# A change to a kernel

A Trainium2 kernel in Tile for eight cores. Each change is traced through the code before it is run; then its result is given, and at the end why.

## The reference

~~~python
import math
import jax, jax.numpy as jnp
from jax import lax
import numpy as np
D_MODEL = 2048
BATCH = 1
SEQ = 512
DEPTH = 1
HEAD_DIM = 64
N_Q_HEADS = 16
N_KV_HEADS = 2
Q_PER_KV = N_Q_HEADS // N_KV_HEADS
ATTN_WIDTH = N_Q_HEADS * HEAD_DIM
KV_WIDTH = N_KV_HEADS * HEAD_DIM
WINDOW = 128
BLOCK = 128
ROPE_THETA = 10000.0
CONV_WIDTH = D_MODEL - ATTN_WIDTH
CONV_GROUPS = CONV_WIDTH // HEAD_DIM
SHORT_CONV_K = 3
MIX_WIDTH = ATTN_WIDTH + CONV_WIDTH
IN_WIDTH = ATTN_WIDTH + 2 * KV_WIDTH + 3 * CONV_WIDTH
D_FF = 5632
FFN_CONV_K = 3
LN_EPS = 1e-5
DEEPNORM_ALPHA = (2 * DEPTH) ** 0.25
DEEPNORM_BETA = (8 * DEPTH) ** -0.25
NEG_INF = -1e30
kernel_name = "hymba_swa_sink_shortconv_convffn_deepnorm"
def layer_norm(x, g, b):
    xf = x.astype(jnp.float32)
    mu = jnp.mean(xf, axis=-1, keepdims=True)
    var = jnp.mean(jnp.square(xf - mu), axis=-1, keepdims=True)
    y = (xf - mu) * lax.rsqrt(var + LN_EPS) * g.astype(jnp.float32) + b.astype(jnp.float32)
    return y.astype(x.dtype)
def causal_depthwise_conv(x, w):
    k = w.shape[0]
    return lax.conv_general_dilated(
        x, w[:, None, :].astype(x.dtype), window_strides=(1,), padding=[(k - 1, 0)],
        dimension_numbers=("NWC", "WIO", "NWC"), feature_group_count=x.shape[-1])
def rope(x, positions):
    half = HEAD_DIM // 2
    inv_freq = ROPE_THETA ** (-jnp.arange(half, dtype=jnp.float32) / half)
    ang = positions.astype(jnp.float32)[:, None] * inv_freq[None, :]
    cos = jnp.cos(ang)[None, :, None, :]
    sin = jnp.sin(ang)[None, :, None, :]
    xf = x.astype(jnp.float32)
    x1, x2 = xf[..., :half], xf[..., half:]
    out = jnp.concatenate([x1 * cos - x2 * sin, x2 * cos + x1 * sin], axis=-1)
    return out.astype(x.dtype)
def sliding_window_gqa(q, k, v, sinks):
    b, s = q.shape[0], q.shape[1]
    n = s // BLOCK
    qb = q.reshape(b, n, BLOCK, N_KV_HEADS, Q_PER_KV, HEAD_DIM)
    def band(t):
        tb = t.reshape(b, n, BLOCK, N_KV_HEADS, HEAD_DIM)
        prev = jnp.pad(tb, ((0, 0), (1, 0), (0, 0), (0, 0), (0, 0)))[:, :-1]
        return jnp.concatenate([prev, tb], axis=2)
    kb, vb = band(k), band(v)
    scores = jnp.einsum("bnqkgd,bnskd->bnkgqs", qb.astype(jnp.float32),
                        kb.astype(jnp.float32)) * (HEAD_DIM ** -0.5)
    qi = jnp.arange(BLOCK)[:, None]
    kj = jnp.arange(2 * BLOCK)[None, :]
    diff = BLOCK + qi - kj
    kpos = (jnp.arange(n)[:, None, None] - 1) * BLOCK + kj[None]
    valid = (diff >= 0) & (diff < WINDOW) & (kpos >= 0)
    scores = jnp.where(valid[None, :, None, None], scores, NEG_INF)
    sink = jnp.broadcast_to(
        sinks.astype(jnp.float32).reshape(1, 1, N_KV_HEADS, Q_PER_KV, 1, 1),
        scores.shape[:-1] + (1,))
    probs = jax.nn.softmax(jnp.concatenate([scores, sink], axis=-1), axis=-1)[..., :-1]
    out = jnp.einsum("bnkgqs,bnskd->bnqkgd", probs.astype(v.dtype), vb)
    return out.reshape(b, s, ATTN_WIDTH)
def setup_float32(seed: int = 0) -> dict:
    key = jax.random.key(0)
    ks = jax.random.split(key, 12)
    f32 = jnp.float32
    x = jax.random.normal(ks[0], (BATCH, SEQ, D_MODEL), f32)
    w_in = jax.random.normal(ks[1], (DEPTH, D_MODEL, IN_WIDTH), f32) * D_MODEL ** -0.5
    attn_sinks = jax.random.normal(ks[2], (DEPTH, N_Q_HEADS), f32) * 0.5
    short_conv_w = jax.random.normal(ks[3], (DEPTH, SHORT_CONV_K, CONV_WIDTH), f32) * SHORT_CONV_K ** -0.5
    w_out = jax.random.normal(ks[4], (DEPTH, MIX_WIDTH, D_MODEL), f32) * (MIX_WIDTH ** -0.5 * DEEPNORM_BETA)
    ln1_g = 1.0 + 0.02 * jax.random.normal(ks[5], (DEPTH, D_MODEL), f32)
    ln1_b = 0.02 * jax.random.normal(ks[6], (DEPTH, D_MODEL), f32)
    ffn_w_up = jax.random.normal(ks[7], (DEPTH, D_MODEL, 2 * D_FF), f32) * D_MODEL ** -0.5
    ffn_conv_w = jax.random.normal(ks[8], (DEPTH, FFN_CONV_K, 2 * D_FF), f32) * FFN_CONV_K ** -0.5
    ffn_w_down = jax.random.normal(ks[9], (DEPTH, D_FF, D_MODEL), f32) * (D_FF ** -0.5 * DEEPNORM_BETA)
    ln2_g = 1.0 + 0.02 * jax.random.normal(ks[10], (DEPTH, D_MODEL), f32)
    ln2_b = 0.02 * jax.random.normal(ks[11], (DEPTH, D_MODEL), f32)
    return {"x": x, "w_in": w_in, "attn_sinks": attn_sinks, "short_conv_w": short_conv_w,
            "w_out": w_out, "ln1_g": ln1_g, "ln1_b": ln1_b, "ffn_w_up": ffn_w_up,
            "ffn_conv_w": ffn_conv_w, "ffn_w_down": ffn_w_down, "ln2_g": ln2_g, "ln2_b": ln2_b}
def reference_float32(x, w_in, attn_sinks, short_conv_w, w_out, ln1_g, ln1_b,
              ffn_w_up, ffn_conv_w, ffn_w_down, ln2_g, ln2_b):
    b, s = x.shape[0], x.shape[1]
    positions = jnp.arange(s)
    split_pts = [ATTN_WIDTH,
                 ATTN_WIDTH + KV_WIDTH,
                 ATTN_WIDTH + 2 * KV_WIDTH,
                 ATTN_WIDTH + 2 * KV_WIDTH + CONV_WIDTH,
                 ATTN_WIDTH + 2 * KV_WIDTH + 2 * CONV_WIDTH]
    for l in range(DEPTH):
        proj = jnp.einsum("bsd,de->bse", x, w_in[l])
        q, k, v, gate_b, gate_c, h = jnp.split(proj, split_pts, axis=-1)
        q = rope(q.reshape(b, s, N_Q_HEADS, HEAD_DIM), positions)
        k = rope(k.reshape(b, s, N_KV_HEADS, HEAD_DIM), positions)
        v = v.reshape(b, s, N_KV_HEADS, HEAD_DIM)
        attn = sliding_window_gqa(q, k, v, attn_sinks[l])
        conv = gate_b * causal_depthwise_conv(gate_c * h, short_conv_w[l])
        mix = jnp.concatenate([attn, conv], axis=-1)
        y = jnp.einsum("bsm,md->bsd", mix, w_out[l])
        x = layer_norm(DEEPNORM_ALPHA * x + y, ln1_g[l], ln1_b[l])
        u = jnp.einsum("bsd,df->bsf", x, ffn_w_up[l])
        u = causal_depthwise_conv(u, ffn_conv_w[l])
        a, g = jnp.split(u, 2, axis=-1)
        y = jnp.einsum("bsf,fd->bsd", jax.nn.silu(a) * g, ffn_w_down[l])
        x = layer_norm(DEEPNORM_ALPHA * x + y, ln2_g[l], ln2_b[l])
    return x
_drawn_inputs = setup_float32
def setup_float32(seed=0):
    import zlib
    import numpy as np
    out = dict(_drawn_inputs(seed))
    spreads = {}
    factors = {'attn_sinks': 22.813, 'ln2_g': 8.208, 'ln2_b': 8.33}
    for name, (base, spread) in spreads.items():
        noise = np.random.default_rng([zlib.crc32(name.encode()), seed]).standard_normal(out[name].shape)
        drawn = base * np.exp(spread * noise) if base else spread * noise
        out[name] = __import__('jax').numpy.asarray(drawn.astype(out[name].dtype))
    for name, factor in factors.items():
        out[name] = (out[name] * factor).astype(out[name].dtype)
    return out
def setup_inputs():
    return {k: jnp.asarray(v).astype(jnp.bfloat16) for k, v in setup_float32(0).items()}
def reference(**inputs):
    out = reference_float32(**{k: v.astype(jnp.float32) for k, v in inputs.items()})
    return jax.tree.map(lambda v: v.astype(jnp.bfloat16), out)
~~~

## The kernel

This version passes the check below. Lines that stand in the diff are not repeated here, as marked.

~~~python
import numpy as np
import ml_dtypes
from concourse import bass, mybir
BF = mybir.dt.bfloat16
F32 = mybir.dt.float32
OP = mybir.AluOpType
AF = mybir.ActivationFunctionType
ALL = ("core_a", "core_b", "hbm")
ALPHA = 2.0 ** 0.25
EPS = 1e-5
NEG = -1e30
H = 256
def input_shard_spec():
    return {
        "w_out": (None, None, ALL),
        "ffn_w_down": (None, None, ALL),
        "short_conv_w": (None, None, ALL),
        "attn_sinks": (None, ALL),
    }
def _constants():
    mats = np.zeros((128, 4, 128), np.float32)
    mats[:, 0, :] = np.eye(128)
    for b in (0, 64):
        for i in range(32):
            mats[b + 32 + i, 1, b + i] = -1.0
            mats[b + i, 1, b + 32 + i] = 1.0
    for i in range(64):
        mats[i, 2, i] = 1.0
        mats[i, 2, 64 + i] = 1.0
    for b in (0, 64):
        for i in range(32):
            mats[32 + i, 3, b + i] = -1.0
            mats[i, 3, b + 32 + i] = 1.0
    inv = 10000.0 ** (-np.arange(32, dtype=np.float64) / 32)
    ang = np.arange(512, dtype=np.float64)[None, :] * inv[:, None]
    trig = np.stack([np.tile(np.cos(ang), (4, 1)), np.tile(np.sin(ang), (4, 1))], 1)
    return mats.astype(ml_dtypes.bfloat16), trig.astype(np.float32).astype(ml_dtypes.bfloat16)
def kernel(tc, ins, outs):
    nc = tc.nc
    PE, V, A, G, SP = nc.tensor, nc.vector, nc.scalar, nc.gpsimd, nc.sync
    x, w_in, w_up, w_dn = ins["x"], ins["w_in"], ins["ffn_w_up"], ins["ffn_w_down"]
    cw = ins["ffn_conv_w"]
    out = outs[0]
    mats_np, trig_np = _constants()
    mats_d = nc.inline_tensor(mats_np, name="c_mats")
    trig_d = nc.inline_tensor(trig_np, name="c_trig")
    from contextlib import ExitStack
    with ExitStack() as es:
        pp = es.enter_context(tc.sbuf_pool(name="pp", bufs=1))
        wp = es.enter_context(tc.sbuf_pool(name="wp", bufs=1))
        tp = es.enter_context(tc.sbuf_pool(name="tp", bufs=2))
        ps = es.enter_context(tc.psum_pool(name="ps", bufs=8))
        KB = 1024
        def bank(shape, dt, name):
            return ps.tile(shape, dt, tag="b", name=name)
        xin = wp.tile([128, 4, 2048], BF, name="xin", offset=0)
        xT = wp.tile([128, 16, 512], BF, name="xT", offset=16 * KB)
        wi = [wp.tile([128, 16, 128], BF, name=f"wi{i}", offset=(32 + 4 * i) * KB) for i in range(5)]
        HW = H + 2
        hR = [[wp.tile([128, 8, HW], BF, name=f"hR{h}{j}", offset=52 * KB + (2 * h + j) * 4160) for j in range(2)] for h in range(2)]
        mR = [pp.tile([128, 8 * 130], F32, name=f"mR{i}") for i in range(4)]
        mRv = [[mR[h * 2 + p][:].bitcast(BF)[:, 0 : 8 * H].rearrange("p (r f) -> p r f", r=8) for p in range(2)] for h in range(2)]
# ... lines 63 to 72 stand in the diff
        wo = pp.tile([128, 16, 256], BF, name="wo")
        wuA = [pp.tile([128, 16, 256], BF, name=f"wuA{s}") for s in range(2)]
        KB0 = 9
# ... lines 76 to 82 stand in the diff
        sinkb = pp.tile([128, 2], BF, name="sinkb")
        kr = pp.tile([128, 640], BF, name="kr")
        vtok = pp.tile([128, 4, 64], BF, name="vtok")
        chs = pp.tile([128, 514], BF, name="chs")
        ones = pp.tile([128, 128], BF, name="ones")
        mhalf = pp.tile([128, 2], F32, name="mhalf")
        stc = pp.tile([128, 11, 2], F32, name="stc")
        pid = SP.partition_id()
# ... lines 91 to 104 stand in the diff
        SP.dma_start(out=xin[:, 0, :], in_=x[0, 0:128, :])
        SP.dma_start(out=xin[:, 1, :], in_=x[0, 128:256, :])
        def load_wi(i, cols):
            o = 0
            for c0, n in cols:
                SP.dma_start(out=wi[i][:, :, o : o + n], in_=w_in[0, :, bass.ds(c0, n)].rearrange("(k p) f -> p k f", p=128))
                o += n
        load_wi(0, [((pid // 4) * 64 + 1024, 64), ((pid // 4) * 64 + 1152, 64)])
        SP.dma_start(out=xin[:, 2, :], in_=x[0, 256:384, :])
# ... lines 114 to 132 stand in the diff
        for q in range(2):
            for s in range(2):
                pace(wuA[s][:, q * 8 : q * 8 + 8, :], w_up[0, q * 1024 : q * 1024 + 1024, bass.ds(pid * 704 + 5632 * s, 256)].rearrange("(k p) f -> p k f", p=128))
        def load_wuB(t, k0, ka, kb):
            for s in range(2):
# ... lines 138 to 143 stand in the diff
        V.memset(chs[:, 0:2], 0.0)
        G.memset(mask[:], 0.0)
# ... lines 146 to 152 stand in the diff
        def gather(dst, src, acq):
            s = cc.sems[sem_i[0]]
            sem_i[0] += 1
            inc = cc.remote_dma_broadcast_einops(dst, src, remote_sem=s, repeat="R p f -> S p R f")
            cc.wait_inc(s, 16, acquire=[acq])
        def copy_to(eng, o, i):
            if eng is A:
                A.activation(o, i, AF.Copy)
            else:
                V.tensor_copy(o, i)
        def tr_block(tb):
            for g in range(2):
                t = bank([128, 8, 128], BF, f"xt{tb}{g}")
                for j in range(8):
                    kb = g * 8 + j
                    PE.transpose(t[:, j, :], xin[:, tb, kb * 128 : (kb + 1) * 128], ident)
                copy_to((V, A)[g], xT[:, g * 8 : g * 8 + 8, tb * 128 : (tb + 1) * 128], t[:])
        def proj(i, h):
            t = bank([128, H], F32, f"pj{i}{h}")
            for k in range(16):
                PE.matmul(t[:], wi[i][:, k, :], xT[:, k, h * H : (h + 1) * H], start=(k == 0), stop=(k == 15))
            return t
        def cosv(h):
# ... lines 176 to 184 stand in the diff
            vt = bank([128, 2, 128], BF, f"vt{h}")
            for b in range(2):
                PE.transpose(vt[:, b, :], kvb[:, b * 128 : (b + 1) * 128], ident)
            A.activation(vtok[:, 2 * h : 2 * h + 2, :], vt[:, :, 64:128], AF.Copy)
            t1 = tp.tile([128, H], BF, tag="t1")
            t2 = tp.tile([128, H], BF, tag="t2")
# ... lines 191 to 199 stand in the diff
            t2 = tp.tile([128, H], BF, tag="t2")
            qr = tp.tile([128, H], BF, tag="qr")
            V.tensor_tensor(t1[:], qb[:], cosv(h), op=OP.mult)
            V.tensor_tensor(t2[:], qd[:], sinv(h), op=OP.mult)
            V.tensor_tensor(qr[:], t1[:], t2[:], op=OP.add)
            return qr
        def scores(h, qr):
            ss = wp.tile([128, 2, 2, 256], F32, name=f"ss{h}", offset=4 * KB * h)
            mx = tp.tile([128, 4], F32, tag="mx")
            for hd in range(2):
                sp = bank([128, 2, 256], F32, f"sp{h}{hd}")
                for b in range(2):
                    PE.matmul(sp[:, b, :], qr[hd * 64 : hd * 64 + 64, b * 128 : (b + 1) * 128],
                              kr[hd * 64 : hd * 64 + 64, (2 * h + b) * 128 : (2 * h + b) * 128 + 256], start=True, stop=True)
                for b in range(2):
                    V.tensor_tensor_reduce(out=ss[:, hd, b, :], in0=sp[:, b, :], in1=mask[:, h + b if h == 0 else 1, :],
                                           scale=1.0, scalar=sink[:, hd : hd + 1], op0=OP.add, op1=OP.max,
                                           accum_out=mx[:, hd * 2 + b : hd * 2 + b + 1])
            ng = tp.tile([128, 4], F32, tag="ng")
            V.tensor_scalar(ng[:], mx[:], -1.0, None, op0=OP.mult)
            ek = tp.tile([128, 4], F32, tag="ek")
# ... lines 221 to 230 stand in the diff
            V.reciprocal(rc[:], dn[:])
            for u in range(4):
                V.tensor_scalar(pu[:, u, :], pu[:, u, :], rc[:, u : u + 1], None, op0=OP.mult)
            return pu
        def ptr(h, pn):
            pT = wp.tile([128, 8, 128], BF, name=f"pT{h}", offset=(12 + 2 * h) * KB)
            t = bank([128, 8, 128], BF, f"pt{h}")
            for u in range(4):
                for kb in range(2):
                    PE.transpose(t[:, u * 2 + kb, :], pn[:, u, kb * 128 : (kb + 1) * 128], ident)
            V.tensor_copy(pT[:, 0:4, :], t[:, 0:4, :])
            A.activation(pT[:, 4:8, :], t[:, 4:8, :], AF.Copy)
            return pT
        def pv(h, pT):
            o = bank([128, H], F32, f"pv{h}")
            for hd in range(2):
                for b in range(2):
                    kbs = [kb for kb in range(2) if 2 * h + b - 1 + kb >= 0]
                    for kb in kbs:
                        PE.matmul(o[hd * 64 : hd * 64 + 64, b * 128 : (b + 1) * 128], vtok[:, 2 * h + b - 1 + kb, :],
                                  pT[:, (hd * 2 + b) * 2 + kb, :], start=(kb == kbs[0]), stop=(kb == kbs[-1]))
            ma = tp.tile([128, H], BF, tag="ma")
            A.activation(ma[:], o[:], AF.Copy)
            gather(mRv[h][0], ma[:], mR[2 * h][:])
        def conv_c(h, t):
            cb = tp.tile([128, H], BF, tag="cb")
            A.activation(cb[:], t[:], AF.Copy)
            return cb
        def conv_h(h, t, cb):
            b0 = h * H
            V.tensor_tensor(chs[:, 2 + b0 : 2 + b0 + H], t[:], cb[:], op=OP.mult)
# ... lines 262 to 270 stand in the diff
            V.tensor_tensor(mc[:], t[:], y3[:], op=OP.mult)
            gather(mRv[h][1], mc[:], mR[2 * h + 1][:])
        tr_block(0)
        tr_block(1)
# ... lines 275 to 316 stand in the diff
        wd = wp.tile([128, 44, 256], BF, name="wd", offset=16 * KB)
        us = [wp.tile([128, 516], BF, name=f"us{c}", offset=16 * KB + 44 * 512 + c * 1056) for c in range(11)]
        x1o = wp.tile([128, 2, 512], BF, name="x1o", offset=50 * KB)
        for c in range(11):
            V.memset(us[c][:, 0:2], 0.0)
        for r in range(8):
            pace(wd[:, r * 5 : r * 5 + 5, :], w_dn[0, r * 704 : r * 704 + 640, :].rearrange("(j p) f -> p j f", p=128))
        wdv = w_dn[0, :, :].rearrange("(i e q) f -> e q i f", i=4, e=2)
        for e in range(2):
            pace(wd[e * 64 : e * 64 + 64, 40:44, :], wdv[e, 640:704, :, :])
        def oproj(h, j):
            t = bank([128, H], F32, f"op{h}{j}")
            for k in range(16):
                PE.matmul(t[:], wo[:, k, j * 128 : (j + 1) * 128], mRv[h][k // 8][:, k % 8, :], start=(k == 0), stop=(k == 15))
            hg = tp.tile([128, H], BF, tag="ma")
            V.scalar_tensor_tensor(hg[:], t[:], gown[:, j : j + 1], xoG[:, j, h * H : (h + 1) * H], op0=OP.mult, op1=OP.add)
            gather(hR[h][j][:, :, 0:H], hg[:], hR[h][j][:])
            hb = tp.tile([128, H], BF, tag=f"hb{j}")
            V.tensor_tensor(hb[:], xoT[:, j, h * H : (h + 1) * H], t[:], op=OP.add)
            sq = tp.tile([128, H], BF, tag=f"sq{j}", bufs=1)
            A.activation(sq[:], hb[:], AF.Square)
            return hb, sq
        def stats(h, hs):
            t = bank([128, 4], F32, f"st{h}")
            for tb in range(2):
                for s in range(2):
                    for j in range(2):
                        PE.matmul(t[:, tb * 2 + s : tb * 2 + s + 1], hs[j][s][:, tb * 128 : (tb + 1) * 128], ones[:, 0:1], start=(j == 0), stop=(j == 1))
            sf = tp.tile([128, 4], F32, tag="sf")
            V.tensor_copy(sf[:], t[:])
            gather(sR[h][:], sf[:], sR[h][:])
        def rstd_of(tot, n, tag):
            me = tp.tile([128, n, 2], F32, tag=tag + "me")
            V.tensor_scalar(me[:], tot, 1.0 / 2048, None, op0=OP.mult)
            m2 = tp.tile([128, n], F32, tag=tag + "m2")
            V.tensor_tensor(m2[:], me[:, :, 0], me[:, :, 0], op=OP.mult)
            va = tp.tile([128, n], F32, tag=tag + "va")
            V.scalar_tensor_tensor(va[:], me[:, :, 1], EPS, m2[:], op0=OP.add, op1=OP.subtract)
            rs = tp.tile([128, n], F32, tag=tag + "rs")
            G.tensor_tensor(rs[:], va[:], mhalf[:, 0:n], op=OP.pow)
            mr = tp.tile([128, n], F32, tag=tag + "mr")
            V.tensor_tensor(mr[:], me[:, :, 0], rs[:], op=OP.mult)
            return rs, mr
        def ln1_scale(h):
            tot = tp.tile([128, 2, 2], F32, tag="tot")
            V.tensor_reduce(tot[:].rearrange("p a b -> p (a b)"), sR[h][:].rearrange("p r c -> p c r"), axis=mybir.AxisListType.X, op=OP.add)
            rs, mr = rstd_of(tot[:], 2, "l1")
            dg = tp.tile([128, 4, 128], BF, tag="dg", bufs=1)
# ... lines 365 to 370 stand in the diff
                    PE.matmul(t[:, i, tb * 128 : (tb + 1) * 128], ones[:], dg[:, i * 2 + tb, :], start=True, stop=True)
            bc = tp.tile([128, 2, H], BF, tag="bc")
            V.tensor_copy(bc[:, 0, :], t[:, 0, :])
            A.activation(bc[:, 1, :], t[:, 1, :], AF.Copy)
            return bc
        def own_x1(h, bc, hs):
            for j in range(2):
                w = x1o[:, j, h * H : (h + 1) * H]
                V.tensor_tensor(w, hs[j][0][:], bc[:, 0, :], op=OP.mult)
                V.tensor_tensor(w, w, bc[:, 1, :], op=OP.subtract)
                V.tensor_scalar(w, w, gown[:, j : j + 1], gown[:, 2 + j : 3 + j], op0=OP.mult, op1=OP.add)
        KO = [r * 2 + j for j in range(2) for r in range(8)]
        def wslice(c, k):
            s, j = divmod(c, 5)
            if c < 10 and j < 2:
                return wuA[s][:, k, j * 128 : j * 128 + 128]
            t, kk = (wuB0, k) if k < KB0 else (wuB1, k - KB0)
            o = 384 if c == 10 else s * 512 + (j - 2) * 128
            return t[:, kk, o : o + 128]
# ... lines 390 to 403 stand in the diff
                V.tensor_copy(stc[:, c, :], t[:, H : H + 2])
            z = tp.tile([128, H], BF, tag="t1")
            m = tp.tile([128, H], BF, tag="t2")
            v0 = tp.tile([128, H], BF, tag="qr")
            v1 = tp.tile([128, H], BF, tag="y2", bufs=2)
            v2 = tp.tile([128, H], BF, tag="y1", bufs=3)
            u = us[c][:, 2 + b0 : 2 + b0 + H]
            V.tensor_tensor(z[:], t[:, 0:H], bc[:, 0, :], op=OP.mult)
            A.activation(m[:], bc[:, 1, :], AF.Identity, scale=stc[:, c, 0:1], bias=stc[:, c, 1:2])
            V.tensor_tensor(u, z[:], m[:], op=OP.add)
            A.activation(v0[:], u, AF.Copy, scale=cvec(c, 2))
# ... lines 415 to 425 stand in the diff
        def act_half(h, t, bc):
# ... lines 427 to 436 stand in the diff
        hsB = [oproj(1, 0)]
        stats(0, hsA)
        hsB.append(oproj(1, 1))
# ... lines 440 to 461 stand in the diff
            for j in range(2):
                PE.transpose(xp[:, tb, j * 128 : (j + 1) * 128], x1o[:, j, tb * 128 : (tb + 1) * 128], ident)
        A.activation(x1t[:], xp[:], AF.Copy)
        gb = wp.tile([128, 2, 2048], BF, name="gb", offset=52 * KB)
        SP.dma_start(out=gb[:, 0, :], in_=ins["ln2_g"][0, :].partition_broadcast(128))
        SP.dma_start(out=gb[:, 1, :], in_=ins["ln2_b"][0, :].partition_broadcast(128))
        def down(tb):
            h, o0 = tb // 2, (tb % 2) * 128
            t = bank([128, 256], F32, f"dn{tb}")
            n = 0
            for j in range(5):
                for r in range(8):
                    PE.matmul(t[:], aR[h][j][:, r, o0 : o0 + 128], wd[:, r * 5 + j, :], start=(n == 0), stop=False)
                    n += 1
            for i in range(4):
                PE.matmul(t[:], aHc[h][:, i, o0 : o0 + 128], wd[:, 40 + i, :], start=False, stop=(i == 3))
            of = tp.tile([128, 130], F32, tag="ho")
            o = of[:].bitcast(BF)
            V.scalar_tensor_tensor(o[:, 0:256], x1t[:, tb, :], ALPHA, t[:], op0=OP.mult, op1=OP.add, accum_out=of[:, 128:129])
# ... lines 481 to 503 stand in the diff
~~~

## The check

Each version is built for the chip and then run in the instruction-level simulator with its race detector on. The run must end, and the outputs must be finite and agree with the reference within bounds. A version can fail by a data race, a semaphore race, a deadlock, NaN or inf, wrong values, a read of memory that it has not written, or a refusal by the build. The simulator fills memory that was never written with NaN and refuses most reads of bytes that still belong to an earlier tile. Tile gives a tile its slot at its first write; tiles of one tag take their slots in the order in which the code first writes them, while other ready work may be reordered; a deadlock over slots is found when the kernel is built.

## Change 1, to the kernel above

~~~diff
--- before.py
+++ after.py
@@ -63,10 +63,11 @@
         oRf = [t[:].rearrange("p (r f) -> p r f", r=8) for t in mR]
         oRv = [t[:].bitcast(BF).rearrange("p (r f) -> p r f", r=8) for t in mR]
         aR = [[pp.tile([128, 8, H], BF, name=f"aR{h}{j}") for j in range(5)] for h in range(2)]
-        aH = [pp.tile([64, 8, H], BF, name=f"aH{h}") for h in range(2)]
+        aHt = pp.tile([128, 8, H], BF, name="aHt")
+        aH = [aHt[64 * h : 64 * h + 64, :, :] for h in range(2)]
         aHc = [pp.tile([128, 4, H], BF, name=f"aHc{h}") for h in range(2)]
         sR = [pp.tile([128, 8, 4], F32, name=f"sR{h}") for h in range(2)]
-        recv = [m for m in mR] + [t for r in hR for t in r] + [t for r in aR for t in r] + aH + sR
+        recv = [m for m in mR] + [t for r in hR for t in r] + [t for r in aR for t in r] + [aHt] + sR
         mats = pp.tile([128, 4, 128], BF, name="mats")
         trig = pp.tile([128, 2, 512], BF, name="trig")
         mask = pp.tile([128, 3, 256], BF, name="mask")
@@ -76,7 +77,8 @@
         wuB0 = pp.tile([128, KB0, 960], BF, name="wuB0")
         xoT = pp.tile([128, 2, 512], BF, name="xoT")
         xoG = pp.tile([128, 2, 512], BF, name="xoG")
-        vrows = pp.tile([128, 128], BF, name="vrows")
+        vrows = pp.tile([64, 128], BF, name="vrows")
+        vw = pp.tile([6, 2, 3, 128], BF, name="vw")
         vec = pp.tile([128, 72], F32, name="vec")
         gown = pp.tile([128, 4], F32, name="gown")
         sink = pp.tile([128, 2], F32, name="sink")
@@ -91,14 +93,14 @@
         pidv = V.partition_id()
         pida = A.partition_id()
         ident = mats[:, 0, :]
-        es.enter_context(tc.manual_schedule(engines={mybir.EngineType.PE, mybir.EngineType.Pool, mybir.EngineType.SP}))
+        es.enter_context(tc.manual_schedule(engines={mybir.EngineType.PE, mybir.EngineType.Pool, mybir.EngineType.SP, mybir.EngineType.DVE, mybir.EngineType.Activation}))
         def after(d, e):
             tc.add_manual_dep(d.ins, e.ins.name, mybir.DependencyInfo(mybir.DependencyClass.Sync, mybir.DependencyReason.DATA), reason="pace")
         paced = []
         def pace(o, i):
             d = SP.dma_start(out=o, in_=i)
-            if len(paced) >= 3:
-                after(d, paced[-3])
+            if len(paced) >= 2:
+                after(d, paced[-2])
             paced.append(d)
             return d
         SP.dma_start(out=mats[:], in_=mats_d[:, :, :])
@@ -114,19 +116,19 @@
         SP.dma_start(out=xin[:, 3, :], in_=x[0, 384:512, :])
         SP.dma_start(out=trig[:], in_=trig_d[:, :, :])
         load_wi(1, [(pid * 128, 128)])
-        V.memset(vrows[:], 0.0)
+        def cw_rows(t):
+            SP.dma_start(out=vw[0:5, :, t, :], in_=cw3[t, :, bass.ds(pid * 704, 640)].rearrange("s (c f) -> c s f", c=5))
         cw3 = cw[0, :, :].rearrange("t (s f) -> t s f", s=2)
         SP.dma_start(out=sinkb[:], in_=ins["attn_sinks"][0, :].partition_broadcast(128))
-        for t in range(3):
-            for s in range(2):
-                SP.dma_start(out=vrows[t * 11 + s * 5 : t * 11 + s * 5 + 5, :], in_=cw[0, t, bass.ds(pid * 704 + 5632 * s, 640)].rearrange("(c f) -> c f", c=5))
-        SP.dma_start(out=vrows[65:68, :], in_=ins["short_conv_w"][0, :, :])
-        SP.dma_start(out=vrows[33:49, :], in_=ins["ln1_g"][0, :].rearrange("(k f) -> k f", f=128))
+        SP.dma_start(out=vrows[32:35, :], in_=ins["short_conv_w"][0, :, :])
         load_wi(2, [(pid * 128 + 2304, 128)])
-        SP.dma_start(out=vrows[49:65, :], in_=ins["ln1_b"][0, :].rearrange("(k f) -> k f", f=128))
-        for t in range(3):
-            SP.dma_start(out=vrows[t * 11 + 10 : t * 11 + 11, :].rearrange("t (s f) -> t s f", s=2), in_=cw3[t : t + 1, :, bass.ds(pid * 704 + 640, 64)])
+        SP.dma_start(out=vrows[0:16, :], in_=ins["ln1_g"][0, :].rearrange("(k f) -> k f", f=128))
+        SP.dma_start(out=vrows[16:32, :], in_=ins["ln1_b"][0, :].rearrange("(k f) -> k f", f=128))
+        cw_rows(0)
         load_wi(3, [(pid * 128 + 3328, 128)])
+        cw_rows(1)
+        cw_rows(2)
+        SP.dma_start(out=vw[5:6, 0, :, :].rearrange("p t (s f) -> p (t s) f", s=2), in_=cw3[:, :, bass.ds(pid * 704 + 640, 64)].rearrange("t s f -> (t s) f"))
         load_wi(4, [(pid * 128 + 1280, 128)])
         for q in range(2):
             pace(wo[:, q * 8 : q * 8 + 8, :], ins["w_out"][0, q * 1024 : q * 1024 + 1024, :].rearrange("(k p) f -> p k f", p=128))
@@ -138,6 +140,8 @@
                 pace(t[:, ka - k0 : kb - k0, s * 512 : s * 512 + 448], w_up[0, ka * 128 : kb * 128, bass.ds(pid * 704 + 5632 * s + 256, 448)].rearrange("(k p) f -> p k f", p=128))
         load_wuB(wuB0, 0, 0, 5)
         load_wuB(wuB0, 0, 5, 9)
+        V.memset(vrows[32:64, :], 0.0)
+        V.memset(vw[:], 0.0)
         V.memset(ones[:], 1.0)
         V.memset(mhalf[:], -0.5)
         V.memset(kr[:, 0:128], 0.0)
@@ -146,7 +150,8 @@
         G.memset(mask[:, 0, 0:128], NEG)
         G.affine_select(out=mask[:], in_=mask[:], pattern=[[0, 3], [1, 256]], compare_op=OP.is_gt, fill=NEG, base=0, channel_multiplier=-1)
         G.affine_select(out=mask[:], in_=mask[:], pattern=[[0, 3], [-1, 256]], compare_op=OP.is_ge, fill=NEG, base=128, channel_multiplier=1)
-        V.tensor_copy(sink[:], sinkb[:])
+        dmy = pp.tile([128, 2], F32, name="dmy")
+        A.activation(dmy[:], mhalf[:], AF.Exp)
         nsem = 4 + 6 + 12 + 4
         cc = es.enter_context(tc.collective(replica_groups=[list(range(8))], shared_outs=[t[:] for t in recv], sems=nsem))
         sem_i = [0]
@@ -176,9 +181,11 @@
             return trig[:, 0, h * H : (h + 1) * H]
         def sinv(h):
             return trig[:, 1, h * H : (h + 1) * H]
-        def kv_post(h, t):
+        def kv_cast(h, t):
             kvb = tp.tile([128, H], BF, tag="kvb", bufs=1)
             A.activation(kvb[:], t[:], AF.Copy)
+            return kvb
+        def kv_post(h, kvb):
             kd = bank([128, 2, H], F32, f"kd{h}")
             PE.matmul(kd[:, 0, :], mats[:, 2, :], kvb[:], start=True, stop=True)
             PE.matmul(kd[:, 1, :], mats[:, 3, :], kvb[:], start=True, stop=True)
@@ -191,9 +198,11 @@
             V.tensor_tensor(t1[:], kd[:, 0, :], cosv(h), op=OP.mult)
             V.tensor_tensor(t2[:], kd[:, 1, :], sinv(h), op=OP.mult)
             V.tensor_tensor(kr[:, 128 + h * H : 128 + (h + 1) * H], t1[:], t2[:], op=OP.add)
-        def q_post(h, t):
+        def q_cast(h, t):
             qb = tp.tile([128, H], BF, tag="qb")
             A.activation(qb[:], t[:], AF.Copy, scale=0.125)
+            return qb
+        def q_post(h, qb):
             qd = bank([128, H], F32, f"qd{h}")
             PE.matmul(qd[:], mats[:, 1, :], qb[:], start=True, stop=True)
             t1 = tp.tile([128, H], BF, tag="t1")
@@ -221,10 +230,12 @@
             sm = tp.tile([128, 4], F32, tag="sm")
             pu = wp.tile([128, 4, 256], BF, name=f"pu{h}", offset=(8 + 2 * h) * KB)
             for hd in range(2):
-                A.activation(ek[:, 2 * hd : 2 * hd + 2], ng[:, 2 * hd : 2 * hd + 2], AF.Exp, bias=sink[:, hd : hd + 1])
                 for b in range(2):
                     u = hd * 2 + b
                     A.activation(pu[:, u, :], ss[:, hd, b, :], AF.Exp, bias=ng[:, u : u + 1], accum_out=sm[:, u : u + 1])
+                A.activation(ek[:, 2 * hd : 2 * hd + 2], ng[:, 2 * hd : 2 * hd + 2], AF.Exp, bias=sink[:, hd : hd + 1])
+            return pu, sm, ek
+        def probs(pu, sm, ek):
             dn = tp.tile([128, 4], F32, tag="dn")
             V.tensor_tensor(dn[:], sm[:], ek[:], op=OP.add)
             rc = tp.tile([128, 4], F32, tag="rc")
@@ -262,9 +273,9 @@
             y1 = tp.tile([128, H], BF, tag="y1", bufs=3)
             y2 = tp.tile([128, H], BF, tag="y2", bufs=2)
             y3 = tp.tile([128, H], BF, tag="y2", bufs=2)
-            V.tensor_scalar(y1[:], chs[:, 2 + b0 : 2 + b0 + H], vec[:, 67:68], None, op0=OP.mult)
-            V.scalar_tensor_tensor(y2[:], chs[:, 1 + b0 : 1 + b0 + H], vec[:, 66:67], y1[:], op0=OP.mult, op1=OP.add)
-            V.scalar_tensor_tensor(y3[:], chs[:, b0 : b0 + H], vec[:, 65:66], y2[:], op0=OP.mult, op1=OP.add)
+            V.tensor_scalar(y1[:], chs[:, 2 + b0 : 2 + b0 + H], vec[:, 70:71], None, op0=OP.mult)
+            V.scalar_tensor_tensor(y2[:], chs[:, 1 + b0 : 1 + b0 + H], vec[:, 69:70], y1[:], op0=OP.mult, op1=OP.add)
+            V.scalar_tensor_tensor(y3[:], chs[:, b0 : b0 + H], vec[:, 68:69], y2[:], op0=OP.mult, op1=OP.add)
             return y3
         def conv_b(h, t, y3):
             mc = tp.tile([128, H], BF, tag="mc", bufs=1)
@@ -275,42 +286,53 @@
         t = proj(0, 0)
         tr_block(2)
         tr_block(3)
-        kv_post(0, t)
+        kvbA = kv_cast(0, t)
         t = proj(0, 1)
-        tq0 = proj(1, 0)
-        kv_post(1, t)
-        tq1 = proj(1, 1)
-        qrA = q_post(0, tq0)
-        A.activation(xoT[:], xT[:, bass.ds(pida * 2, 2), :], AF.Copy, scale=ALPHA)
+        kv_post(0, kvbA)
+        kvbB = kv_cast(1, t)
+        t = proj(1, 0)
+        kv_post(1, kvbB)
+        qbA = q_cast(0, t)
+        t = proj(1, 1)
+        V.tensor_copy(sink[:], sinkb[:])
+        qrA = q_post(0, qbA)
+        qbB = q_cast(1, t)
         t = proj(2, 0)
-        qrB = q_post(1, tq1)
-        pnA = scores(0, qrA)
+        qrB = q_post(1, qbB)
+        pA = scores(0, qrA)
         cbA = conv_c(0, t)
         t = proj(3, 0)
+        pB = scores(1, qrB)
         vp = bank([128, 128], BF, "vp")
-        PE.transpose(vp[:], vrows[:], ident)
-        V.tensor_copy(vec[:], vp[:, 0:72])
+        for i in range(6):
+            PE.transpose(vp[:, i * 6 : i * 6 + 6], vw[:, i % 2, i // 2, :], mats[0:6, 0, 0:6])
+        PE.transpose(vp[:, 64:128], vrows[:], mats[0:64, 0, 0:64])
+        V.tensor_copy(vec[:, 0:36], vp[:, 0:36])
+        V.tensor_copy(vec[:, 36:71], vp[:, 64:99])
         y3A = conv_h(0, t, cbA)
-        pnB = scores(1, qrB)
         t = proj(4, 0)
+        pnA = probs(*pA)
         conv_b(0, t, y3A)
+        A.activation(xoT[:], xT[:, bass.ds(pida * 2, 2), :], AF.Copy, scale=ALPHA)
         t = proj(2, 1)
+        cbB = conv_c(1, t)
         pTA = ptr(0, pnA)
-        cbB = conv_c(1, t)
+        pnB = probs(*pB)
         t = proj(3, 1)
+        y3B = conv_h(1, t, cbB)
         pv(0, pTA)
-        y3B = conv_h(1, t, cbB)
         pTB = ptr(1, pnB)
         t = proj(4, 1)
         conv_b(1, t, y3B)
         pv(1, pTB)
-        V.tensor_copy(gown[:, 0:2], vec[:, bass.ds(pidv * 2 + 33, 2)])
-        V.tensor_copy(gown[:, 2:4], vec[:, bass.ds(pidv * 2 + 49, 2)])
+        A.activation(dmy[:], mhalf[:], AF.Silu)
+        V.tensor_copy(gown[:, 0:2], vec[:, bass.ds(pidv * 2 + 36, 2)])
+        V.tensor_copy(gown[:, 2:4], vec[:, bass.ds(pidv * 2 + 52, 2)])
         for j in range(2):
             V.tensor_scalar(xoG[:, j, :], xoT[:, j, :], gown[:, j : j + 1], None, op0=OP.mult)
-            for h in range(2):
-                V.tensor_scalar(hR[h][j][:, :, H : H + 1], vec[:, 33 + j : 49 : 2].rearrange("p (r o) -> p r o", o=1), -1.0, None, op0=OP.mult)
-                V.tensor_copy(hR[h][j][:, :, H + 1 : H + 2], vec[:, 49 + j : 65 : 2].rearrange("p (r o) -> p r o", o=1))
+        for j in range(2):
+            V.tensor_scalar(hR[0][j][:, :, H : H + 1], vec[:, 36 + j : 52 : 2].rearrange("p (r o) -> p r o", o=1), -1.0, None, op0=OP.mult)
+            V.tensor_copy(hR[0][j][:, :, H + 1 : H + 2], vec[:, 52 + j : 68 : 2].rearrange("p (r o) -> p r o", o=1))
         wuB1 = wp.tile([128, 16 - KB0, 960], BF, name="wuB1", offset=0)
         load_wuB(wuB1, KB0, KB0, 13)
         load_wuB(wuB1, KB0, 13, 16)
@@ -365,6 +387,8 @@
             for i, v in enumerate((rs, mr)):
                 for tb in range(2):
                     V.tensor_scalar(dg[:, i * 2 + tb, :], ident, v[:, tb : tb + 1], None, op0=OP.mult)
+            return dg
+        def ln1_bc(h, dg):
             t = bank([128, 2, H], F32, f"bc{h}")
             for i in range(2):
                 for tb in range(2):
@@ -390,14 +414,12 @@
         def up_mm(c, h):
             n = HW if h == 0 else H
             t = bank([128, HW], F32, f"up{h}{c}")
-            if h == 0 and c == 7:
-                for w in (wuB0, wuB1):
-                    V.tensor_copy(w[:, :, 448:512], w[:, :, 896:960])
             for i, k in enumerate(KO):
                 PE.matmul(t[:, 0:n], wslice(c, k), hR[h][k % 2][:, k // 2, 0:n], start=(i == 0), stop=(i == 15))
             return t
         def cvec(c, tap):
-            return vec[:, tap * 11 + c : tap * 11 + c + 1]
+            i = tap * 12 + (5 if c == 10 else c if c < 5 else c + 1)
+            return vec[:, i : i + 1]
         def conv_u(c, h, t, bc):
             b0 = h * H
             if h == 0:
@@ -415,11 +437,10 @@
             V.scalar_tensor_tensor(v1[:], us[c][:, 1 + b0 : 1 + b0 + H], cvec(c, 1), v0[:], op0=OP.mult, op1=OP.add)
             V.scalar_tensor_tensor(v2[:], us[c][:, b0 : b0 + H], cvec(c, 0), v1[:], op0=OP.mult, op1=OP.add)
             return v2
-        def act_pair(j, h, ta, tg, bc):
-            va = conv_u(j, h, ta, bc)
-            vg = conv_u(5 + j, h, tg, bc)
+        def act_pair(j, h, va, tg, bc):
             sa = tp.tile([128, H], BF, tag="qb")
             A.activation(sa[:], va[:], AF.Silu)
+            vg = conv_u(5 + j, h, tg, bc)
             at = tp.tile([128, H], BF, tag="ma")
             V.tensor_tensor(at[:], sa[:], vg[:], op=OP.mult)
             gather(aR[h][j][:], at[:], aR[h][j][:])
@@ -427,10 +448,12 @@
             v2 = conv_u(10, h, t, bc)
             sa = tp.tile([128, H], BF, tag="qb")
             A.activation(sa[64:128, :], v2[0:64, :], AF.Silu)
-            at = tp.tile([64, H], BF, tag="mc", bufs=1)
-            V.tensor_tensor(at[:], sa[64:128, :], v2[64:128, :], op=OP.mult)
-            gather(aH[h][:], at[:], aH[h][:])
-            av = aH[h][:].rearrange("p (i e) f -> p e i f", e=2)
+            att = tp.tile([128, H], BF, tag="mc", bufs=1)
+            at = att[64 * h : 64 * h + 64, :]
+            V.tensor_tensor(at, sa[64:128, :], v2[64:128, :], op=OP.mult)
+            gather(aH[h], at, aH[h])
+        def half_copy(h):
+            av = aH[h].rearrange("p (i e) f -> p e i f", e=2)
             V.tensor_copy(aHc[h][0:64, :, :], av[:, 0, :, :])
             V.tensor_copy(aHc[h][64:128, :, :], av[:, 1, :, :])
         hsA = [oproj(0, 0), oproj(0, 1)]
@@ -440,22 +463,39 @@
         ta = up_mm(0, 0)
         stats(1, hsB)
         tg = up_mm(5, 0)
-        bcA = ln1_scale(0)
-        act_pair(0, 0, ta, tg, bcA)
-        for j in range(1, 5):
-            ta, tg = up_mm(j, 0), up_mm(5 + j, 0)
-            if j == 2:
-                bcB = ln1_scale(1)
-            act_pair(j, 0, ta, tg, bcA)
+        dgA = ln1_scale(0)
+        bcA = ln1_bc(0, dgA)
+        act_tile = {}
+        va = conv_u(0, 0, ta, bcA)
+        ta = up_mm(1, 0)
+        dgB = ln1_scale(1)
+        act_pair(0, 0, va, tg, bcA)
+        tg = up_mm(6, 0)
+        bcB = ln1_bc(1, dgB)
+        va = conv_u(1, 0, ta, bcA)
+        act_pair(1, 0, va, tg, bcA)
+        for j in range(2, 5):
+            ta = up_mm(j, 0)
+            va = conv_u(j, 0, ta, bcA)
+            if j == 3:
+                for w in (wuB0, wuB1):
+                    V.tensor_copy(w[:, :, 448:512], w[:, :, 896:960])
+            tg = up_mm(5 + j, 0)
+            act_pair(j, 0, va, tg, bcA)
         t = up_mm(10, 0)
         act_half(0, t, bcA)
+        t = up_mm(10, 1)
         own_x1(0, bcA, hsA)
-        own_x1(1, bcB, hsB)
+        act_half(1, t, bcB)
         for j in range(5):
-            ta, tg = up_mm(j, 1), up_mm(5 + j, 1)
-            act_pair(j, 1, ta, tg, bcB)
-        t = up_mm(10, 1)
-        act_half(1, t, bcB)
+            ta = up_mm(j, 1)
+            va = conv_u(j, 1, ta, bcB)
+            tg = up_mm(5 + j, 1)
+            act_pair(j, 1, va, tg, bcB)
+            if j == 0:
+                own_x1(1, bcB, hsB)
+            if j in (1, 3):
+                half_copy(j // 2)
         x1t = wp.tile([128, 4, 256], BF, name="x1t", offset=13 * KB + 512)
         xp = bank([128, 4, 256], BF, "x1ps")
         for tb in range(4):
@@ -481,23 +521,37 @@
             sq = tp.tile([128, 256], BF, tag="cb")
             A.activation(sq[:], o[:, 0:256], AF.Square, accum_out=of[:, 129:130])
             gather(oRf[tb], of[:], mR[tb][:])
-        def finish(tb):
-            rv = oRv[tb]
-            rf = oRf[tb]
-            tot = tp.tile([128, 1, 2], F32, tag="tot2")
-            V.tensor_reduce(tot[:].rearrange("p a b -> p (a b)"), rf[:, :, 128:130].rearrange("p r c -> p c r"), axis=mybir.AxisListType.X, op=OP.add)
-            rs, mr = rstd_of(tot[:], 1, "l2")
-            st = wp.tile([128, 8, 256], BF, name=f"so{tb}", offset=(60 + 4 * (tb % 2)) * KB)
-            for g in range(2):
-                y = st[:, g * 4 : g * 4 + 4, :]
-                V.tensor_scalar(y, rv[:, g * 4 : g * 4 + 4, 0:256], rs[:, 0:1], mr[:, 0:1], op0=OP.mult, op1=OP.subtract)
-                gg = gb[:, 0, g * 1024 : (g + 1) * 1024].rearrange("p (r f) -> p r f", r=4)
-                bb = gb[:, 1, g * 1024 : (g + 1) * 1024].rearrange("p (r f) -> p r f", r=4)
-                V.tensor_tensor(y, y, gg, op=OP.mult)
-                V.tensor_tensor(y, y, bb, op=OP.add)
-                SP.dma_start(out=out[0, tb * 128 : (tb + 1) * 128, g * 1024 : (g + 1) * 1024], in_=y.rearrange("p r f -> p (r f)"))
-        for tb in range(4):
-            down(tb)
-            if tb:
-                finish(tb - 1)
-        finish(3)
+        def ln2_stats(tb):
+            tot = tp.tile([128, 2], F32, tag="tot2")
+            V.tensor_reduce(tot[:], oRf[tb][:, :, 128:130].rearrange("p r c -> p c r"), axis=mybir.AxisListType.X, op=OP.add)
+            me = tp.tile([128, 1], F32, tag="l2me")
+            V.tensor_scalar(me[:], tot[:, 0:1], 1.0 / 2048, None, op0=OP.mult)
+            m2 = tp.tile([128, 1], F32, tag="l2m2")
+            V.tensor_scalar(m2[:], me[:], me[:, 0:1], EPS, op0=OP.mult, op1=OP.subtract)
+            va = tp.tile([128, 1], F32, tag="l2va")
+            V.scalar_tensor_tensor(va[:], tot[:, 1:2], 1.0 / 2048, m2[:], op0=OP.mult, op1=OP.subtract)
+            rs = tp.tile([128, 1], F32, tag="l2rs")
+            G.tensor_tensor(rs[:], va[:], mhalf[:, 0:1], op=OP.pow)
+            return me, rs
+        stg = {}
+        def ln2_piece(tb, r0, r1, me, rs):
+            if tb not in stg:
+                stg[tb] = wp.tile([128, 8, 256], BF, name=f"so{tb}", offset=(60 + 4 * (tb % 2)) * KB + 256)
+            y = stg[tb][:, r0:r1, :]
+            n = r1 - r0
+            gg, bb = [gb[:, i, r0 * 256 : r1 * 256].rearrange("p (r f) -> p r f", r=n) for i in range(2)]
+            V.tensor_scalar(y, oRv[tb][:, r0:r1, 0:256], me[:, 0:1], rs[:, 0:1], op0=OP.subtract, op1=OP.mult)
+            V.tensor_tensor(y, y, gg, op=OP.mult)
+            V.tensor_tensor(y, y, bb, op=OP.add)
+            SP.dma_start(out=out[0, tb * 128 : (tb + 1) * 128, r0 * 256 : r1 * 256], in_=y.rearrange("p r f -> p (r f)"))
+        down(0)
+        down(1)
+        for tb in range(1, 4):
+            m = ln2_stats(tb - 1)
+            ln2_piece(tb - 1, 0, 4, *m)
+            if tb < 3:
+                down(tb + 1)
+            ln2_piece(tb - 1, 4, 8, *m)
+        m = ln2_stats(3)
+        for i in range(4):
+            ln2_piece(3, 2 * i, 2 * i + 2, *m)
~~~

### Trace

1. The diff, in order.
   - `aH` becomes two 64-partition halves of one `aHt`, and `recv` shrinks by one entry.
   - `vrows` shrinks to 64 rows, and `vw` [6, 2, 3, 128] is new.
   - `manual_schedule` adds DVE and Activation, and `pace` looks back 2 instead of 3.
   - Tap loads are rebuilt: `cw_rows`, one DMA into `vw[5:6, 0]`, and new `vrows` rows. The memset of `vrows` leaves its place before the loads.
   - `V.memset(vrows[32:64, :], 0.0)` and `V.memset(vw[:], 0.0)` appear after `load_wuB`; a dummy Exp is added.
   - Cast and post are split for kv and q; `scores` and `probs` are split.
   - Short-conv columns move to 68..70.
   - The main order is rewritten: `vp` takes seven transposes, and the trailing columns of `hR` are written for h=0 only.
   - `ln1_scale` is split, `cvec` is renumbered, `act_pair`, `act_half` and the new `half_copy` are rearranged, and LN2 is rewritten.

2. `aHt`. For h=0, `at` is partitions 0..63 of `att` and the destination is `aHt[0:64]`; for h=1 both are 64..127. The two gathers write disjoint partitions. `half_copy(0)` runs at j=1 and `half_copy(1)` at j=3, both after `act_half(0)` and `act_half(1)` in code, and before `down`. `gather` takes its wait before these reads. In `V.tensor_tensor(at, sa[64:128, :], v2[64:128, :])` both SBUF inputs start in the same quadrant, so the two-input hazard in the Trainium skill's VectorE page does not apply. This place closes.

3. `pace` with `paced[-2]`. The third paced DMA waits on the first, the fourth on the second, and each edge points backwards to an earlier SP DMA. No cycle arises from those edges.

4. The indices of `vec`. Transpose i writes `vp[:, i*6 : i*6+6]` from s = i%2, tap = i//2, so the column is tap·12 + s·6 + row. `cvec` gives c=0 → 0, c=4 → 4, c=5 → 6, c=9 → 10, and c=10 → row 5 of s=0. These agree. For tap 2, c=9 the column is 34, below 36. From `vrows`, rows 0..15 land at 36..51, rows 16..31 at 52..67, and rows 32..34 at 68..70. The copy of `vp[:, 64:99]` is 35 columns into 36..70. `gown` reads from 36 and 52, and `conv_h` reads 68, 69, 70. The numbering is consistent.

5. Who writes `vw` and `vrows` last before the transposes? In code order the writers of `vw` and of `vrows[32:64, :]` are:
   - `SP.dma_start(out=vrows[32:35, :], in_=ins["short_conv_w"]...)`
   - `cw_rows(0)`, `cw_rows(1)`, `cw_rows(2)`, each into `vw[0:5, :, t, :]`
   - the DMA into `vw[5:6, 0, :, :]`
   - after `load_wi(4, ...)`, the `wo`, `wuA` and `wuB0` loads: `V.memset(vrows[32:64, :], 0.0)` and `V.memset(vw[:], 0.0)`.

   Does the memset go first because it sits on another engine? Dependencies follow the order in which the code issues accesses: a write to bytes that an earlier instruction writes is a WAW dependency. The memset on DVE therefore waits for the five DMAs and then stores zeros over what they brought. Manual scheduling of DVE keeps DVE's own order and does not turn the dependency round. In the old code `V.memset(vrows[:], 0.0)` stood before every load, and that place is removed.

   Does a later line write the rows again? `cw_rows` is called three times, all before the memset, and no printed line writes `vw` or `vrows` afterwards. The left-out lines between the memsets and the mask fill hold at most a few of the passing version's lines, which cannot name `vw`.

6. Following the zeros. All 6·2·3·128 elements of `vw` are zero at the transposes, so `vec[:, 0:36]` is zero. In `vrows`, rows 32..34 are inside 32..64 and are zero, so `vec[:, 68:71]` is zero. Rows 0..31 survive, so ln1_g and ln1_b are right.

   `conv_h` then gives y1 = chs·0, y2 = 0, y3 = 0, so `conv_b` sends `mc` = t·0 = 0: half of the mix width is zero. In `conv_u`, v0 = u·`cvec(c, 2)` = 0, v1 = 0, v2 = 0 for every c. `Silu` of zero is zero, times vg = 0, so every `aR` and `aHc` is zero and `down` adds t = 0. The output is the second norm of ALPHA·x1 alone, with x1 lacking the conv half. All finite.

   Would the difference be visible? w_out and w_down are scaled so that the branches contribute a sizeable fraction of the residual, and ln2_g is enlarged by 8.208. The loss of a whole FFN and of half the mix cannot fit a bf16-level bound.

7. Does anything fail earlier? The DMA into `vw[5:6, 0]` has an output of [1, 6, 64] and an input of [6, 64] after `"t s f -> (t s) f"`; the strides 11264 and 5632 merge (2·5632 = 11264), and both sides hold 384 elements. Whether the builder minds the leading 1 is not shown, so it remains a small chance of a refusal. The memset of `vrows` starts at partition 32 and that of `vw` at 0. The transposes give [128, 6] with a 6×6 identity and [128, 64] with a 64×64 one, matched.

8. Slots under in-order DVE and Activation. `kvb` (bufs=1) is reused after `kv_post(0, kvbA)`. `sm` and `ek` have two live tiles in two slots. `dg` (bufs=1) is read by `ln1_bc(0, dgA)` before `dgB` is written. `y3A` is consumed by `conv_b(0)` before `conv_h(1)`. In the pair loop `va` is one of three `y1` slots. Banks: `proj(3, 0)` with two score banks and `vp` stays well under 8. No cycle appears.

9. Remaining places. Columns 256 and 257 of `hR[1]` are now unwritten, and `up_mm(c, 1)` uses n = H, so they are not read. The copy to `w[:, :, 448:512]` at j=3 precedes `up_mm(10, 0)`. `so1` ends at 64 KiB + 256 + 4096 = 69888 bytes, the very end of `hR` (53248 + 4·4160). LN2: m2 = me² − EPS and va = E[x²] − m2, which is var + EPS; subtract, then multiply, is right.

10. Weighing. The zeroing of the conv taps follows from code order on every schedule and gives finite wrong output. The DMA's shape form is a lesser, unsettled possibility of a refusal. The forecast is wrong values.

Verdict before the run: it gives wrong values (chance of passing: 4 in 100).

### Result

The version gave wrong values.

~~~text
AssertionError: relative error 4.382678e-01 > 2e-2
assert 0.43826776233307424 < 0.02
~~~

## Trying a fix

Step 5 found it, and step 6 followed the zeros: the late memsets of `vw` and `vrows[32:64, :]` wipe all conv taps, hence a finite output with relative error 0.438 against 2e-2. The fill of `vw` must precede the tap loads, since `vw[5:6, 1]` still needs zeros, and the fill of `vrows[32:64, :]` goes ahead of them with it.

~~~diff
--- before.py
+++ after.py
@@ -117,4 +117,6 @@
         SP.dma_start(out=trig[:], in_=trig_d[:, :, :])
         load_wi(1, [(pid * 128, 128)])
+        V.memset(vrows[32:64, :], 0.0)
+        V.memset(vw[:], 0.0)
         def cw_rows(t):
             SP.dma_start(out=vw[0:5, :, t, :], in_=cw3[t, :, bass.ds(pid * 704, 640)].rearrange("s (c f) -> c s f", c=5))
@@ -141,6 +143,4 @@
         load_wuB(wuB0, 0, 0, 5)
         load_wuB(wuB0, 0, 5, 9)
-        V.memset(vrows[32:64, :], 0.0)
-        V.memset(vw[:], 0.0)
         V.memset(ones[:], 1.0)
         V.memset(mhalf[:], -0.5)
~~~

Each tap DMA now follows the fill of its bytes, so the loads survive and only the unloaded bytes stay zero. No buffer, semaphore or bank is added, and DVE waits for no DMA at these fills. The failed run ended without a race or a refusal. The remaining risk is a second numerical fault, in the tap numbering or the halves, that the zeroed branches hid; steps 2, 4 and 9 make that small. Chance of passing: 90 in 100.

The patched version passed the check.

The pass confirms that moving the two fills removes the only fault the check met, and that no fault it catches lay behind it; no chip ran this version. The patch cures the fault. The fills again precede the tap loads, as the full fill of `vrows` did before the change, so the change's late placing of them is given up, and SP's tap loads wait for DVE's fills. The printed code shows no other place to mend.

## Why change 1 failed

The rule is Tile's: a write to bytes that an earlier line of the code writes is ordered after that write, on whatever engine it stands. A fill placed last therefore wins over the loads on every schedule. Before the change `V.memset(vrows[:], 0.0)` stood ahead of every load into `vrows`, and the same rule let the loads win. A chip, not run, would be harmed too, because the semaphores enforce the same order.

The trace in hindsight. Steps 5 and 6 decided it and hold. Step 3 is right: its edges do point backwards. Step 5 says "waits for the five DMAs"; its own list holds five, one under the fill of `vrows` and four under the fill of `vw`, which agrees. Step 9's 69888 is 53248 + 16640, and 65536 + 256 + 4096 is also 69888. But 4160 is the spacing of the `hR` tiles, not their size: each holds 8·258·2 = 4128 bytes, so the last one ends at 69856, and "the very end of `hR`" in step 9 is off by 32 bytes, with no bearing on the result.

The result settles step 7's doubt: the build accepted the [1, 6, 64] output, since the run reached a comparison. Step 5 speaks of left-out lines between the memsets and the mask fill, but there are none: the kernel and the diff together print all of them, and none names `vw` or `vrows`, so its conclusion stands. The patched version's pass bears out steps 2, 4 and 9 on the places that the zeros had hidden, within the check's bounds.

To carry over. When a zero fill of a partly loaded tile moves, or the loads move around it, check that the fill still precedes every load into those bytes in code order, because Tile will faithfully order a late fill after them.
